# A change to a kernel

A Trainium2 kernel in Tile. Each change is traced through the code before it is run; then its result is given, and at the end why.

## The inputs

From the reference program:

~~~python
D_MODEL = 1024
BATCH = 1
SEQ = 256
DEPTH = 2
CTX_LEN = 256
GRID_W = 64
HEAD_DIM = 64
N_MOD = 9
D_FF = 2816
EPS = 1e-6
NEG_INF = -1e30
NA_HEADS = 4
NA_WIN_H_MAX = 8
NA_WIN_W = 16
NA_QCB = 16
NA_KCB = 32
NA_WIDTH = NA_HEADS * HEAD_DIM
POOL_WINDOWS = (2, 4, 8, 16)
POOL_GROUPS = 4
POOL_WIDTH = 256
POOL_GC = POOL_WIDTH // POOL_GROUPS
GQA_Q_HEADS = 8
GQA_KV_HEADS = 2
GQA_GROUP = GQA_Q_HEADS // GQA_KV_HEADS
GQA_QB = 128
GQA_Q_WIDTH = GQA_Q_HEADS * HEAD_DIM
GQA_KV_WIDTH = GQA_KV_HEADS * HEAD_DIM
ROPE_THETA = 10000.0
OFF_A_Q = 0
OFF_A_K = OFF_A_Q + NA_WIDTH
OFF_A_V = OFF_A_K + NA_WIDTH
OFF_B_U = OFF_A_V + NA_WIDTH
OFF_C_Q = OFF_B_U + POOL_WIDTH
OFF_C_K = OFF_C_Q + GQA_Q_WIDTH
OFF_C_V = OFF_C_K + GQA_KV_WIDTH
D_IN = OFF_C_V + GQA_KV_WIDTH
D_MIX = NA_WIDTH + POOL_WIDTH + GQA_Q_WIDTH
kernel_name = 'hybrid_na_pool_gqa_macaron_dit'
_drawn_inputs = setup_inputs
def setup_inputs(seed: int = 0) -> dict:
    key = jax.random.key(seed)
    ks = jax.random.split(key, 20)
    nrm = jax.random.normal
    f32 = jnp.float32
    return {
        'x': nrm(ks[0], (BATCH, SEQ, D_MODEL), f32),
        'c': nrm(ks[1], (BATCH, D_MODEL), f32),
        'ctx': nrm(ks[2], (BATCH, CTX_LEN, D_MODEL), f32),
        'c_ctx': nrm(ks[3], (D_MODEL,), f32),
        'w_ada': nrm(ks[4], (DEPTH, D_MODEL, N_MOD * D_MODEL), f32) * D_MODEL ** -0.5,
        'b_ada': nrm(ks[5], (DEPTH, N_MOD * D_MODEL), f32) * 0.02,
        'norm_g': 1.0 + 0.05 * nrm(ks[6], (DEPTH, 3, D_MODEL), f32),
        'ffn1_up': nrm(ks[7], (DEPTH, D_MODEL, 2 * D_FF), f32) * D_MODEL ** -0.5,
        'ffn1_down': nrm(ks[8], (DEPTH, D_FF, D_MODEL), f32) * D_FF ** -0.5,
        'ffn2_up': nrm(ks[9], (DEPTH, D_MODEL, 2 * D_FF), f32) * D_MODEL ** -0.5,
        'ffn2_down': nrm(ks[10], (DEPTH, D_FF, D_MODEL), f32) * D_FF ** -0.5,
        'w_in': nrm(ks[11], (DEPTH, D_MODEL, D_IN), f32) * D_MODEL ** -0.5,
        'w_out': nrm(ks[12], (DEPTH, D_MIX, D_MODEL), f32) * D_MIX ** -0.5,
        'na_rpb': nrm(ks[13], (DEPTH, NA_HEADS, 2 * NA_WIN_H_MAX - 1, 2 * NA_WIN_W - 1), f32) * 0.1,
        'pool_w': nrm(ks[14], (DEPTH, POOL_GROUPS, POOL_GC, POOL_GC), f32) * POOL_GC ** -0.5,
        'pool_scale': 1.0 + 0.1 * nrm(ks[15], (DEPTH, POOL_WIDTH), f32),
        'q_norm_g': 1.0 + 0.05 * nrm(ks[16], (DEPTH, HEAD_DIM), f32),
        'k_norm_g': 1.0 + 0.05 * nrm(ks[17], (DEPTH, HEAD_DIM), f32),
        'final_g': 1.0 + 0.05 * nrm(ks[18], (D_MODEL,), f32),
    }
def setup_inputs(seed=0):
    import zlib
    import numpy as np
    out = dict(_drawn_inputs(seed))
    spreads = {}
    factors = {'na_rpb': 8.0, 'q_norm_g': 8.0, 'k_norm_g': 8.0}
    for name, (base, spread) in spreads.items():
        noise = np.random.default_rng([zlib.crc32(name.encode()), seed]).standard_normal(out[name].shape)
        drawn = base * np.exp(spread * noise) if base else spread * noise
        out[name] = __import__('jax').numpy.asarray(drawn.astype(out[name].dtype))
    for name, factor in factors.items():
        out[name] = (out[name] * factor).astype(out[name].dtype)
    return out
~~~

## The kernel

This version passes the check below. Parts that the changes do not touch are left out, as marked.

~~~python
from contextlib import ExitStack
import numpy as np
import concourse.bass as bass
import concourse.tile as tile
from concourse import mybir
from concourse._compat import with_exitstack
F32 = mybir.dt.float32
F32R = mybir.dt.float32r
I32 = mybir.dt.int32
AF = mybir.ActivationFunctionType
ALU = mybir.AluOpType
AX = mybir.AxisListType
D = 1024
KD = 8
TX = 256
NT = 512
DFF = 2816
NEG = -1.0e30
EPS = 1e-6
RSQRT_MAGIC = 1597463007.0
FPARTS = [(0, 8), (8, 8), (16, 6)]
RAW_BUFS = 3
T2K = 10
W_BUFS = 7
@with_exitstack
def dit_kernel(
# ... lines 27 to 33 left out
):
    nc = tc.nc
    PSUM = bass.MemoryType.PSUM
    const = ctx.enter_context(tc.tile_pool(name="const", bufs=1))
    rawp = ctx.enter_context(tc.tile_pool(name="rawp", bufs=RAW_BUFS))
    wp = ctx.enter_context(tc.tile_pool(name="wp", bufs=W_BUFS))
    actp = ctx.enter_context(tc.tile_pool(name="actp", bufs=2))
    tmp = ctx.enter_context(tc.tile_pool(name="tmp", bufs=3))
    small = ctx.enter_context(tc.tile_pool(name="small", bufs=3))
    dramp = ctx.enter_context(tc.tile_pool(name="dramp", bufs=1, space=bass.MemoryType.DRAM))
    ps_mm = ctx.enter_context(tc.tile_pool(name="ps_mm", bufs=5, space=PSUM))
    ps_aux = ctx.enter_context(tc.tile_pool(name="ps_aux", bufs=2, space=PSUM))
    ps_ada = ctx.enter_context(tc.tile_pool(name="ps_ada", bufs=1, space=PSUM))
    PE, ACT, DVE, POOL, SP = nc.tensor, nc.scalar, nc.vector, nc.gpsimd, nc.sync
    hT = const.tile([128, KD, NT], F32, name="hT")
    ident = const.tile([128, 128], F32, name="ident")
    rot = const.tile([128, 128], F32, name="rot")
    rope = const.tile([128, 2, TX], F32, name="rope")
    mask = const.tile([128, 64], mybir.dt.uint32, name="mask")
    ones = const.tile([128, 1], F32, name="ones")
    hind = const.tile([128, 2], F32, name="hind")
    colsA = const.tile([128, 128], F32, name="colsA")
    colsB = const.tile([128, 96], F32, name="colsB")
    sc = const.tile([128, KD, 32], F32, name="sc")
    modT = const.tile([128, 144, 2], F32, name="modT")
    gsc = const.tile([128, 6, KD, 2], F32, name="gsc")
    hgt = const.tile([128, 4, KD, 2], F32, name="hgt")
    bm = const.tile([128, 2048], F32, name="bm")
    pwbd = const.tile([128, 2, 128], F32, name="pwbd")
    def mm_bank(dt=F32):
        return ps_mm.tile([128, 512], dt, tag="mm", name="mm")
    def aux_bank():
        return ps_aux.tile([128, 512], F32, tag="aux", name="aux")
    pending = []
    clock = [0.0]
    def later(us, fn):
        pending.append([clock[0] + us, fn])
    def tick(us):
        clock[0] += us
        while True:
            ready = [p for p in pending if p[0] <= clock[0]]
            if not ready:
                return
            p = min(ready, key=lambda q: q[0])
            pending.remove(p)
            p[1]()
    def flush():
        while pending:
            p = min(pending, key=lambda q: q[0])
            pending.remove(p)
            p[1]()
    stream = []
    st = {"load": 0, "raws": 0, "split": 0, "out": 0}
    slots = {}
    def add_main(src3, shape, splits):
        stream.append(("main", src3, shape, splits))
    def add_ada(g, k):
        stream.append(("ada", g, k))
    def emit_load():
        item = stream[st["load"]]
        raw = rawp.tile([128, 2048], F32, tag="raw", name="raw")
# ... lines 95 to 116 left out
    def loads():
        while raw_wants and st["raws"] < RAW_BUFS:
            st["raws"] += 1
            raw_wants.pop(0)()
        while st["load"] < len(stream) and st["raws"] < RAW_BUFS:
            emit_load()
    ada_ps = {}
    def ada_quantum(g, k, raw):
        if k == 0:
            ada_ps[g] = ps_ada.tile([128, 512], F32, tag="ada", name="ada")
        ps = ada_ps[g]
        for j in range(4):
            PE.matmul(out=ps[32 * j:32 * j + 32, :], lhsT=sc[:, k, :], rhs=raw[:, j * 512:(j + 1) * 512],
                      start=(k == 0), stop=(k == KD - 1))
        st["raws"] -= 1
        loads()
        if k == KD - 1:
            ada_finish(g)
    def ada_finish(g):
        ps = ada_ps.pop(g)
        sb = tmp.tile([128, 512], F32, tag="t2k", bufs=T2K, name="adasb")
        ACT.copy(out=sb, in_=ps)
# ... lines 139 to 156 left out
    def derived(l, mod):
        sl = modT[:, l * 72 + mod * 8:l * 72 + mod * 8 + 8, :]
        i = mod // 3
        if mod % 3 == 1:
            o = 72 + (l * 3 + i) * 8
            DVE.scalar_tensor_tensor(
                out=gsc[:, l * 3 + i], in0=sl, scalar=1.0,
                in1=colsA[:, o:o + 8, None].to_broadcast([128, 8, 2]), op0=ALU.add, op1=ALU.mult)
        elif mod in (2, 8):
            DVE.tensor_scalar(out=hgt[:, l * 2 + (mod == 8)], in0=sl, scalar1=0.5, scalar2=None, op0=ALU.mult)
    def next_main():
        while st["split"] < len(stream) and stream[st["split"]][0] == "ada" and ("raw", st["split"]) in slots:
            _, g, k = stream[st["split"]]
            raw = slots.pop(("raw", st["split"]))
            later(0.0, lambda g=g, k=k, raw=raw: ada_quantum(g, k, raw))
            st["split"] += 1
        return ("raw", st["split"]) in slots and stream[st["split"]][0] == "main"
    def emit_split():
# ... lines 175 to 178 left out
        _, src, shape, splits = stream[i]
# ... lines 180 to 182 left out
        sl = splits[j](v)
        n0, n1 = sl.shape[1], sl.shape[2]
        w = wp.tile([128, 2, 1024], F32R, tag="w", name="w")
        wh = w[:, 0, 0:n0 * n1].rearrange("p (a b) -> p a b", a=n0)
        wl = w[:, 1, 0:n0 * n1].rearrange("p (a b) -> p a b", a=n0)
        ACT.copy(out=wh, in_=sl)
        DVE.tensor_tensor(out=wl, in0=sl, in1=wh.bitcast(F32), op=ALU.subtract)
# ... lines 190 to 202 left out
    def pump():
        while st["out"] < st["look"] and next_main():
            emit_split()
    def take():
        while st["nslot"] <= st["take"]:
            emit_split()
        s = slots.pop(("w", st["take"]))
        st["take"] += 1
        return s
    def done(n=1):
        st["out"] -= n
        pump()
    MM = {512: 0.2138, 256: 0.1079}
    def mm3(ps, pairs, n, start, stop):
        last = len(pairs) - 1
        for i, ((wh, wl), (ah, al)) in enumerate(pairs):
            PE.matmul(out=ps, lhsT=wh, rhs=ah, start=start and i == 0, stop=False)
            PE.matmul(out=ps, lhsT=wh, rhs=al, start=False, stop=False)
            PE.matmul(out=ps, lhsT=wl, rhs=ah, start=False, stop=stop and i == last)
            tick(3 * MM[n])
    def wcol(slot, k, j):
        return slot[0][:, k, j * 128:(j + 1) * 128], slot[1][:, k, j * 128:(j + 1) * 128]
    def acol(a, k, lo, hi):
        return a[:, 0, k, lo:hi], a[:, 1, k, lo:hi]
    accs = {}
    def acc_chunk(v, k):
        cols = slice(v * TX, v * TX + TX)
        sq = tmp.tile([128, TX], F32, tag="sq", bufs=2, name="sq")
        if k == 0:
            accs[v] = tmp.tile([128, TX], F32, tag=f"acc{v}", bufs=1, name="acc")
            ACT.activation(out=accs[v], in_=hT[:, k, cols], func=AF.Square)
        else:
            ACT.activation(out=sq, in_=hT[:, k, cols], func=AF.Square)
            DVE.tensor_tensor(out=accs[v], in0=accs[v], in1=sq, op=ALU.add)
    def rsqrt(v, n, shape, scale):
        vv = small.tile([128, 40], F32, tag="rs_v", name="rs_v")[:, 0:n].rearrange(*shape) if shape else small.tile([128, 40], F32, tag="rs_v", name="rs_v")[:, 0:n]
        y = small.tile([128, 40], F32, tag="rs_y", name="rs_y")
        t = small.tile([128, 40], F32, tag="rs_t", name="rs_t")
        yf, tf = y[:, 0:n], t[:, 0:n]
        DVE.tensor_scalar(out=vv, in0=v, scalar1=scale, scalar2=EPS, op0=ALU.mult, op1=ALU.add)
        DVE.tensor_scalar(out=yf.bitcast(I32), in0=vv.bitcast(I32), scalar1=-0.5, scalar2=RSQRT_MAGIC, op0=ALU.mult, op1=ALU.add)
        for _ in range(3):
            DVE.scalar_tensor_tensor(out=tf, in0=yf, scalar=-0.5, in1=yf, op0=ALU.mult, op1=ALU.mult)
            DVE.tensor_tensor(out=tf, in0=tf, in1=vv, op=ALU.mult)
            DVE.scalar_tensor_tensor(out=yf, in0=tf, scalar=1.5, in1=yf, op0=ALU.add, op1=ALU.mult)
        return yf
    rstds = {}
    def stat(v):
        ps = aux_bank()
        for tb in range(2):
            PE.matmul(out=ps[:, tb:tb + 1], lhsT=accs[v][:, tb * 128:(tb + 1) * 128], rhs=ones, start=True, stop=True)
        rstds[v] = rsqrt(ps[:, 0:2], 2, None, 1.0 / D)
    def apply(v, i, a):
        rb = aux_bank()
        for tb in range(2):
            PE.matmul(out=rb[:, tb * 128:(tb + 1) * 128], lhsT=rstds[v][:, tb:tb + 1].to_broadcast([128, 128]), rhs=ident, start=True, stop=True)
        cols = slice(v * TX, v * TX + TX)
        l, n = divmod(i, 3)
        def low(k, t):
            ah, al = acol(a, k, v * TX, v * TX + TX)
            sh = modT[:, l * 72 + 3 * n * 8 + k, v:v + 1]
            DVE.scalar_tensor_tensor(out=al, in0=t, scalar=sh, in1=ah.bitcast(F32), op0=ALU.add, op1=ALU.subtract)
        prev = None
        for k in range(KD):
            t = tmp.tile([128, TX], F32, tag="nt", bufs=3, name="nt")
            DVE.scalar_tensor_tensor(out=t, in0=hT[:, k, cols], scalar=gsc[:, i, k, v:v + 1], in1=rb[:, 0:TX], op0=ALU.mult, op1=ALU.mult)
            ACT.activation(out=acol(a, k, v * TX, v * TX + TX)[0], in_=t, func=AF.Identity, bias=modT[:, l * 72 + 3 * n * 8 + k, v:v + 1])
            if prev:
                low(*prev)
            prev = (k, t)
        low(*prev)
    def act_tile(dt=F32R):
        t = actp.tile([128, 8192], dt, tag="act", name="act")
        return t.rearrange("p (s k t) -> p s k t", s=2, k=KD)
    def resid(ps, k, v, gate):
        cols = slice(v * TX, v * TX + TX)
        DVE.scalar_tensor_tensor(out=hT[:, k, cols], in0=ps, scalar=gate[:, k, v:v + 1], in1=hT[:, k, cols], op0=ALU.mult, op1=ALU.add)
    def halves(both):
        return (0, 1) if both else (0,)
    def proj_out(src, kl, ppair, gate, both, final, after):
        nsl = 2 // ppair
        for dp in range(4 if not final else 2):
            sl = [take() for _ in range(nsl)]
            n = NT if both else TX
            pss = [mm_bank() for _ in range(2)]
            for k in range(kl):
                for j in range(2):
                    s = sl[j // ppair]
                    mm3(pss[j][:, 0:n], [(wcol(s, k, j % ppair), src(k, 0, n))], n, k == 0, k == kl - 1)
            for j in range(2):
                for v in halves(both):
                    resid(pss[j][:, v * TX:v * TX + TX], 2 * dp + j, v, gate)
                    if final:
                        acc_chunk(v, 2 * dp + j)
            done(nsl)
        if not final:
            return
        sls = [[take() for _ in range(nsl)] for dp in range(2)]
        for v in halves(both):
            for dp in range(2):
                ps = mm_bank()
                for j in range(2):
                    s = sls[dp][j // ppair]
                    mm3(ps[:, j * TX:(j + 1) * TX], [(wcol(s, k, j % ppair), src(k, v * TX, v * TX + TX)) for k in range(kl)], TX, True, True)
                    if v == (1 if both else 0) and (ppair == 1 or j == 1):
                        done(1)
                for j in range(2):
                    resid(ps[:, j * TX:(j + 1) * TX], 4 + 2 * dp + j, v, gate)
                    acc_chunk(v, 4 + 2 * dp + j)
            after(v)
    def boundary(i):
        a = {}
        def after(v):
            def go():
                if "t" not in a:
                    a["t"] = act_tile()
                apply(v, i, a["t"])
            later(2.0, lambda: stat(v))
            later(4.5, go)
        return a, after
    def up_evac(pa, pb, g, m, nm, lo, hi):
        shp = "p (m t) -> p m t"
        n = nm * (hi - lo)
        s = tmp.tile([128, 512], F32, tag="t2k", bufs=T2K, name="sil")
        u = tmp.tile([128, 512], F32, tag="t2k", bufs=T2K, name="gf")
        ACT.activation(out=s[:, 0:n], in_=pa[:, 0:n], func=AF.Silu)
        def rest():
            DVE.tensor_tensor(out=u[:, 0:n], in0=s[:, 0:n], in1=pb[:, 0:n], op=ALU.mult)
            uv = u[:, 0:n].rearrange(shp, m=nm)
            gh, gl = g[:, 0, m:m + nm, lo:hi], g[:, 1, m:m + nm, lo:hi]
            ACT.copy(out=gh, in_=uv)
            DVE.tensor_tensor(out=gl, in0=uv, in1=gh.bitcast(F32), op=ALU.subtract)
        return rest
    def ffn(a, gate, both, after, split_first, prep=None):
        n = NT if both else TX
        for pi, (f0, nf) in enumerate(FPARTS):
            if pi == 1 and prep:
                prep()
            g = act_tile()
            m = 0
            if pi == 0 and split_first:
                sl = [take() for _ in range(4)]
                for v in halves(both):
                    lo, hi = v * TX, v * TX + TX
                    pa, pb = mm_bank(), mm_bank()
                    for j in range(2):
                        for w, ps in ((0, pa), (1, pb)):
                            mm3(ps[:, j * TX:(j + 1) * TX], [(wcol(sl[2 * j + w], k, 0), acol(a["t"], k, lo, hi)) for k in range(KD)], TX, True, True)
                            if v == (1 if both else 0):
                                done(1)
                    up_evac(pa, pb, g, 0, 2, lo, hi)()
                m = 2
            while m < nf:
                pa, pb = mm_bank(), mm_bank()
                s = take()
                mm3(pa[:, 0:n], [(wcol(s, k, 0), acol(a["t"], k, 0, n)) for k in range(KD)], n, True, True)
                rest = up_evac(pa, pb, g, m, 1, 0, n)
                done()
                s = take()
                mm3(pb[:, 0:n], [(wcol(s, k, 0), acol(a["t"], k, 0, n)) for k in range(KD)], n, True, True)
                rest()
                done()
                m += 1
            proj_out(lambda k, lo, hi, g=g: acol(g, k, lo, hi), nf, 1, gate, both, pi == 2, after)
    def ffn_stream(up, down, ada=()):
        ada = list(ada)
        c0 = lambda v: v[:, :, 0:128]
        c1 = lambda v: v[:, :, 128:256]
        def fill():
            if ada:
                add_ada(*ada.pop(0))
        for f0, nf in FPARTS:
            for m in range(0, nf, 2):
                f = (f0 + m) * 128
                for j in range(2):
                    fj = f + j * 128
                    srcs = [up[:, o + fj:o + fj + 128].rearrange("(k p) f -> p k f", p=128) for o in (0, DFF)]
                    add_main(srcs, (KD, 256), [c0, c1])
                    fill()
            for dp in range(4):
                add_main(down[f0 * 128:(f0 + nf) * 128, dp * 256:(dp + 1) * 256].rearrange("(k p) d -> p k d", p=128), (nf, 256), [c0, c1])
        while ada:
            fill()
    def attn_stream(l, ada=()):
        ada = list(ada)
        w = w_in[l]
        c0 = lambda v: v[:, :, 0:128]
        c1 = lambda v: v[:, :, 128:256]
        k0 = lambda v: v[:, 0:4, :]
        k1 = lambda v: v[:, 4:8, :]
        def blk(lo):
            return w[:, lo:lo + 256].rearrange("(k p) f -> p k f", p=128)
        def fill():
            if ada:
                add_ada(*ada.pop(0))
        add_main(blk(256), (KD, 256), [c0, c1])
        fill()
        add_main(blk(1536), (KD, 256), [c0, c1])
        fill()
        add_main(blk(0), (KD, 256), [c0, c1])
        fill()
        add_main(blk(512), (KD, 256), [k0, k1])
# ... lines 405 to 418 left out
    def attn_prep(l):
# ... lines 420 to 424 left out
        tab = dramp.tile([4, 64, 465], F32, tag="tab", name="tab")
        POOL.dma_start(out=tab, in_=bass.AP(tensor=na_rpb.tensor, offset=l * 4 * 465, ap=[[465, 4], [0, 64], [1, 465]]))
        def go():
            braw = rawp.tile([128, 2048], F32, tag="raw", name="braw")
            bv = braw.rearrange("p (t h k) -> p t h k", t=2, h=4)
            for r in range(4):
                for h in range(4):
                    src = bass.AP(tensor=tab.tensor, offset=tab.offset + h * 64 * 465 + (7 - r) * 31 + 15, ap=[[464, 64], [31, 4], [1, 64]])
                    POOL.dma_start(out=bv[64 * (r % 2):64 * (r % 2) + 64, r // 2, h, :].rearrange("p (a b) -> p a b", a=4), in_=src)
            def ready():
                DVE.copy_predicated(
                    out=bm.rearrange("p (t k) -> p t k", k=64),
                    mask=mask[:, None, :].to_broadcast([128, 32, 64]),
                    data=braw.rearrange("p (t k) -> p t k", k=64))
                st["raws"] -= 1
                loads()
            later(15.0, ready)
        raw_wants.append(go)
    pms = {}
    def pool_prep():
        def go():
            pms["t"] = rawp.tile([128, 2048], F32, tag="raw", name="pm")
            POOL.dma_start(out=pms["t"].rearrange("p (b g t) -> p b g t", b=2, g=4), in_=k_pool.rearrange("(b p) g t -> p b g t", p=128))
        raw_wants.append(go)
    qng = lambda l: colsB[:, 92 + l:93 + l]
    kng = lambda l: colsB[:, 94 + l:95 + l]
    def attention(l, a, both):
        nx = NT if both else TX
        B = actp.tile([128, 8192], F32, tag="act", name="qkv")
        o0 = [0]
        def carve(n, pat, **kw):
            r = B[:, o0[0]:o0[0] + n].rearrange(pat, **kw)
            o0[0] += n
            return r
        qa = carve(1024, "p (c t) -> p c t", c=2)
        ka = carve(1024, "p (c t) -> p c t", c=2)
        va = carve(1024, "p (b f) -> p b f", b=4)
        u = carve(1024, "p (b f) -> p b f", b=4)
        qc = carve(2048, "p (c t) -> p c t", c=4)
        kc = carve(512, "p t -> p t")
        vc = carve(512, "p (b f) -> p b f", b=4)
        vcT = carve(512, "p t -> p t")
        A = a["t"]
        pool_prep()
        bmv = bm.rearrange("p (t h k) -> p t h k", t=2, h=4)
        sl = [take() for _ in range(4)]
        def k_post():
            pst = aux_bank()
            for tb in range(4):
                PE.matmul(out=pst[:, tb * 2:tb * 2 + 2], lhsT=ksq[:, tb * 128:(tb + 1) * 128], rhs=hind, start=True, stop=True)
            rk = rsqrt(pst[:, 0:8], 8, None, 1.0 / 64)
            rotate(kc[:, 0:TX].rearrange("p (c t) -> p c t", c=1), 1)
            rkb = small.tile([128, 4, 128], F32, tag="rkb", bufs=1, name="rkb")
            DVE.tensor_copy(
                out=rkb.rearrange("p b (h d) -> p (b h) d", h=2),
                in_=rk[:, :, None].to_broadcast([128, 8, 64]))
            def fin():
                rb = aux_bank()
                for tb in range(4):
                    PE.matmul(out=rb[:, tb * 128:(tb + 1) * 128], lhsT=rkb[:, tb, :], rhs=ident, start=True, stop=True)
                DVE.tensor_tensor(out=kc, in0=kc, in1=rb, op=ALU.mult)
                vt = aux_bank()
                for tb in range(4):
                    PE.transpose(vt[:, tb * 128:(tb + 1) * 128], vcT[:, tb * 128:(tb + 1) * 128], ident)
                ACT.copy(out=vc.rearrange("p b f -> p (b f)"), in_=vt)
            later(3.0, fin)
        def rotate(q, n):
            rp = aux_bank()
            rv = rp[:, 0:n * TX].rearrange("p (c t) -> p c t", c=n)
            for i in range(n):
                PE.matmul(out=rv[:, i, :], lhsT=rot, rhs=q[:, i, :], start=True, stop=True)
            t = tmp.tile([128, 512], F32, tag="t2k", bufs=T2K, name="rot_t")
            tv = t[:, 0:n * TX].rearrange("p (c t) -> p c t", c=n)
            DVE.tensor_tensor(out=tv, in0=rv, in1=rope[:, 1:2, :].to_broadcast([128, n, TX]), op=ALU.mult)
            POOL.tensor_tensor(out=q, in0=q, in1=rope[:, 0:1, :].to_broadcast([128, n, TX]), op=ALU.mult)
            DVE.tensor_tensor(out=q, in0=q, in1=tv, op=ALU.add)
        ksq = tmp.tile([128, 512], F32, tag="t2k", bufs=T2K, name="ksq")
        for v in (0, 1):
            lo, hi = v * TX, v * TX + TX
            for b in range(2):
                ps = mm_bank()
                for j in range(2):
                    mm3(ps[:, j * TX:(j + 1) * TX], [(wcol(sl[2 * b + j], k, 0), acol(A, k, lo, hi)) for k in range(KD)], TX, True, True)
                    if v == 1:
                        done(1)
                if b == 0:
                    ACT.copy(out=ka[:, :, lo:hi], in_=ps.rearrange("p (c t) -> p c t", c=2))
                else:
                    ACT.activation(out=kc[:, lo:hi], in_=ps[:, 0:TX], func=AF.Copy, scale=kng(l))
                    ACT.activation(out=ksq[:, lo:hi], in_=ps[:, 0:TX], func=AF.Square)
                    ACT.copy(out=vcT[:, lo:hi], in_=ps[:, TX:NT])
        later(1.5, k_post)
        for j in range(2):
            s = take()
            ps = mm_bank()
            mm3(ps[:, 0:nx], [(wcol(s, k, 0), acol(A, k, 0, nx)) for k in range(KD)], nx, True, True)
            ACT.activation(out=qa[:, j, 0:nx], in_=ps[:, 0:nx], func=AF.Copy, scale=0.125)
            done()
        def token_major(dst, nb):
            s0, s1 = take(), take()
            for tb in range(nb):
                ps = mm_bank()
                pairs = []
                for k in range(KD):
                    s = s0 if k < 4 else s1
                    pairs.append((acol(A, k, tb * 128, tb * 128 + 128), (s[0][:, k % 4, :], s[1][:, k % 4, :])))
                mm3(ps[:, 0:TX], pairs, TX, True, True)
                (ACT.copy if tb % 2 else DVE.tensor_copy)(out=dst[:, tb, :], in_=ps[:, 0:TX])
            done(2)
        token_major(va, 4)
        nb = nx // 128
        token_major(u, nb)
        O = [None]
        rq8 = small.tile([128, 40], F32, tag="rq8", bufs=1, name="rq8")
        PT = {}
        def rows(kind, h):
            if kind == "na":
                return 64 * (h % 2), qa[:, h // 2], ka[:, h // 2]
            return 64 * (h // 4), qc[:, h % 4], kc
        def scores(br, kind, hs, t):
            S = [mm_bank() for _ in hs]
            for tt in ((t,) if br == "x" else (0, 1)):
                for i, h in enumerate(hs):
                    p0, q, k = rows(kind, h)
                    q0 = tt * 128 + (0 if br == "x" else TX)
                    PE.matmul(out=S[i] if br == "x" else S[i][:, tt * TX:(tt + 1) * TX], lhsT=q[p0:p0 + 64, q0:q0 + 128],
                              rhs=k[p0:p0 + 64, (0 if br == "x" else TX):NT], start=True, stop=True)
            tick(0.9)
            return [soft(br, kind, h, t, S[i]) for i, h in enumerate(hs)]
        def soft(br, kind, h, t, S):
            n = 1 if br == "x" else 2
            w = 512 // n
            nm = small.tile([128, 8], F32, tag="nm", bufs=6, name="nm")
            P = tmp.tile([128, 512], F32, tag="t2k", bufs=T2K, name="P")
# ... lines 559 to 568 left out
            def norm():
                DVE.reciprocal(out=nm[:, 4:4 + n], in_=nm[:, 2:2 + n])
                for i in range(n):
                    DVE.tensor_scalar(out=P[:, i * w:(i + 1) * w], in0=P[:, i * w:(i + 1) * w], scalar1=nm[:, 4 + i:5 + i], scalar2=None, op0=ALU.mult)
            return P, norm
        evn = [0]
        def flip(br, kind, hs, t, Ps):
            nkb = 4 if br == "x" else 2
            for h, (P, _) in zip(hs, Ps):
                key = (br, kind, h // 2)
                if key not in PT:
                    PT[key] = [wp.tile([128, 2, nkb, TX], F32, tag="w", name="PT"), 0]
# ... lines 581 to 614 left out
        qst = mm_bank()
        st["look"] = 3
        for j in range(2):
            sl = [take(), take()]
            for i in range(2):
                cchunk = 2 * j + i
                ps = mm_bank()
                wq = [s.rearrange("p (k t) c -> p k (t c)", t=2) for s in sl[i]]
                prs = [((wq[0][:, k], wq[1][:, k]), acol(A, k, 0, nx)) for k in range(KD)]
                mm3(ps[:, 0:nx], prs, nx, True, True)
                done()
                ACT.activation(out=qc[:, cchunk, 0:nx], in_=ps[:, 0:nx], func=AF.Copy, scale=qng(l))
                sq = tmp.tile([128, 512], F32, tag="t2k", bufs=T2K, name="qsq")
                ACT.activation(out=sq[:, 0:nx], in_=ps[:, 0:nx], func=AF.Square)
                def qstat(sq=sq, cchunk=cchunk):
                    for tb in range(nb):
                        o = tb * 8 + cchunk
                        PE.matmul(out=qst[:, o:o + 5:4], lhsT=sq[:, tb * 128:(tb + 1) * 128], rhs=hind, start=True, stop=True)
                later(1.5, qstat)
            later(2.0, lambda j=j: rotate(qc[:, 2 * j:2 * j + 2, 0:TX], 2))
        O[0] = act_tile()
        OT = O[0]
        def rq_ready():
            rq = rsqrt(qst[:, 0:nb * 8], nb * 8, None, 1.0 / 64)
            DVE.tensor_scalar(out=rq8[:, 0:nb * 8], in0=rq, scalar1=0.125, scalar2=None, op0=ALU.mult)
        later(2.5, rq_ready)
        pmv = pms.pop("t").rearrange("p (b g t) -> p b g t", b=2, g=4)
        def pool(v):
            ps = mm_bank()
            pv_ = ps.rearrange("p (c t) -> p c t", c=2)
            for g in range(4):
                r0 = 64 * (g % 2)
                for tb in range(2):
                    PE.matmul(out=pv_[r0:r0 + 64, g // 2, :], lhsT=u[:, 2 * v + tb, g * 64:(g + 1) * 64], rhs=pmv[:, tb, g, :], start=(tb == 0), stop=(tb == 1))
            tick(2.0)
            y = tmp.tile([128, 512], F32, tag="t2k", bufs=T2K, name="y")
            ACT.copy(out=y, in_=ps)
            def fin():
                ps2 = mm_bank()
                for ch in range(2):
                    PE.matmul(out=ps2[:, ch * TX:(ch + 1) * TX], lhsT=pwbd[:, ch, :], rhs=y[:, ch * TX:(ch + 1) * TX], start=True, stop=True)
                for ch in range(2):
                    s = colsB[:, 88 + 2 * l + ch:89 + 2 * l + ch]
                    oh, ol = acol(OT, 2 + ch, v * TX, v * TX + TX)
                    ACT.activation(out=oh, in_=ps2[:, ch * TX:(ch + 1) * TX], func=AF.Copy, scale=s)
                    DVE.scalar_tensor_tensor(out=ol, in0=ps2[:, ch * TX:(ch + 1) * TX], scalar=s, in1=oh.bitcast(F32), op0=ALU.mult, op1=ALU.subtract)
# ... lines 661 to 667 left out
        def settle(entry):
            for _, norm in entry[1]:
                norm()
# ... lines 671 to 692 left out
        return OT
    def w_out_phase(l, O, both, after):
        gate = modT[:, l * 72 + 40:l * 72 + 48, :]
        pump()
        proj_out(lambda k, lo, hi: acol(O, k, lo, hi), 4, 2, gate, both, False, None)
        tick(0.0)
        flush_now()
        proj_out(lambda k, lo, hi: acol(O, 4 + k, lo, hi), 4, 2, gate, both, True, after)
    def flush_now():
        flush()
# ... lines 703 to 711 left out
    with tc.manual_schedule():
        rowsA = tmp.tile([128, 512], F32, tag="t2k", bufs=T2K, name="rowsA")[:, 0:128]
        rowsB = tmp.tile([128, 512], F32, tag="t2k", bufs=T2K, name="rowsB")[:, 0:128]
# ... lines 715 to 726 left out
        xin = actp.tile([128, 8192], F32, tag="act", name="xin")
# ... lines 728 to 736 left out
        pa = aux_bank()
        PE.transpose(pa[:, 0:128], rowsA, ident)
        DVE.tensor_copy(out=colsA, in_=pa[:, 0:128])
        ACT.activation(out=sc[:, :, 0], in_=colsA[:, 120:128], func=AF.Silu)
        pb = aux_bank()
        PE.transpose(pb[:, 0:96], rowsB[0:96, :], ident[0:96, 0:96])
        DVE.tensor_copy(out=colsB, in_=pb[:, 0:96])
        ACT.activation(out=sc[:, :, 1], in_=colsB[:, 72:80], func=AF.Silu)
        def load_pair(v, k2):
            ps = mm_bank()
            for j in range(2):
                for b in range(2):
                    PE.transpose(ps[:, j * TX + b * 128:j * TX + (b + 1) * 128], xv[:, 2 * v + b, (2 * k2 + j) * 128:(2 * k2 + j + 1) * 128], ident)
            DVE.tensor_copy(out=hT[:, 2 * k2:2 * k2 + 2, v * TX:v * TX + TX], in_=ps.rearrange("p (c t) -> p c t", c=2))
            for j in range(2):
                acc_chunk(v, 2 * k2 + j)
        def first_ada(n):
            for _ in range(n):
                _, g, k = stream[st["split"]]
                raw = slots.pop(("raw", st["split"]))
                st["split"] += 1
                ada_quantum(g, k, raw)
        for k2 in range(4):
            load_pair(0, k2)
        first_ada(2)
        stat(0)
        first_ada(6)
        for b in range(2):
# ... lines 765 to 768 left out
        a = {"t": act_tile()}
        st["look"] = 2
        pump()
        apply(0, 0, a["t"])
        st["look"] = W_BUFS - 1
        pump()
        def ctx_half():
            for k2 in range(4):
                load_pair(1, k2)
            stat(1)
            later(0.5, lambda: apply(1, 0, a["t"]))
        later(4.0, ctx_half)
        for l in range(2):
            both = l == 0
            nxt, after = boundary(3 * l + 1)
            ffn(a, hgt[:, 2 * l], True, after, True, lambda l=l: attn_prep(l))
            O = attention(l, nxt, both)
            nxt2, after2 = boundary(3 * l + 2)
            w_out_phase(l, O, both, after2)
            if not both:
                flush()
            if l == 0:
                a, after3 = boundary(3)
                ffn(nxt2, hgt[:, 1], True, after3, True)
            else:
                ffn(nxt2, hgt[:, 3], False, lambda v: None, True)
        flush()
        ps = aux_bank()
        for tb in range(2):
            PE.matmul(out=ps[:, tb:tb + 1], lhsT=accs[0][:, tb * 128:(tb + 1) * 128], rhs=ones, start=True, stop=True)
        rf = rsqrt(ps[:, 0:2], 2, None, 1.0 / D)
        res = actp.tile([128, 8192], F32, tag="act", name="res")
        rv = res[:, 0:2048].rearrange("p (b d) -> p b d", b=2)
        gv = res[:, 2048:4096].rearrange("p (k t) -> p k t", k=KD)
        for k in range(KD):
            ACT.activation(out=gv[:, k, :], in_=hT[:, k, 0:TX], func=AF.Copy, scale=colsB[:, 80 + k:81 + k])
        for hd in range(2):
            for b in range(2):
                ps = mm_bank()
                for j in range(4):
                    PE.transpose(ps[:, j * 128:(j + 1) * 128], gv[:, 4 * hd + j, b * 128:(b + 1) * 128], ident)
                DVE.tensor_scalar(out=rv[:, b, hd * 512:(hd + 1) * 512], in0=ps, scalar1=rf[:, b:b + 1], scalar2=None, op0=ALU.mult)
                SP.dma_start(out=out[0, b * 128:(b + 1) * 128, hd * 512:(hd + 1) * 512], in_=rv[:, b, hd * 512:(hd + 1) * 512])
def _constants():
# ... lines 813 to 838 left out
_INS = ['x', 'c', 'ctx', 'c_ctx', 'w_ada', 'b_ada', 'norm_g', 'ffn1_up', 'ffn1_down', 'ffn2_up', 'ffn2_down',
        'w_in', 'w_out', 'na_rpb', 'pool_w', 'pool_scale', 'q_norm_g', 'k_norm_g', 'final_g']
_CONST = ['k_ident', 'k_rot', 'k_rope', 'k_mask', 'k_pool']
_OUTS = [((1, 256, 1024), 'float32')]
def kernel(**inputs):
# ... lines 844 to 848 left out
    for name in _INS + _CONST:
        a = np.ascontiguousarray(inputs[name] if name in inputs else consts[name])
        arrays[f"in_{name}_dram"] = a
        args.append(nc.dram_tensor(f"in_{name}_dram", a.shape, mybir.dt.from_np(a.dtype), kind="ExternalInput").ap())
    for i, (shape, dtype) in enumerate(_OUTS):
        dt = mybir.dt.from_np(np.dtype(dtype))
        args.append(nc.dram_tensor(f"out_{i}_dram", shape, dt, kind="ExternalOutput").ap())
# ... lines 856 to 861 left out
~~~

## The check

Each version is built for the chip and then run in the instruction-level simulator with its race detector on. The run must end, and the outputs must be finite and agree with the reference within bounds. A version can fail by a data race, a semaphore race, a deadlock, NaN or inf, wrong values, a read of memory that it has not written, or a refusal by the build. The simulator fills memory that was never written with NaN and refuses most reads of bytes that still belong to an earlier tile. Tile gives a tile its slot at its first write; tiles of one tag take their slots in the order in which the code first writes them, while other ready work may be reordered; a deadlock over slots is found when the kernel is built.

## Change 1, to the kernel above

~~~diff
--- before.py
+++ after.py
@@ -17,10 +17,10 @@
 DFF = 2816
 NEG = -1.0e30
 EPS = 1e-6
-RSQRT_MAGIC = 1597463007.0
+RSQRT_MAGIC = 1597463007.0 - 4194304.0
 FPARTS = [(0, 8), (8, 8), (16, 6)]
 RAW_BUFS = 3
-T2K = 10
+T2K = 9
 W_BUFS = 7
 @with_exitstack
 def dit_kernel(
@@ -226,51 +226,64 @@
         return a[:, 0, k, lo:hi], a[:, 1, k, lo:hi]
     accs = {}
     def acc_chunk(v, k):
-        cols = slice(v * TX, v * TX + TX)
-        sq = tmp.tile([128, TX], F32, tag="sq", bufs=2, name="sq")
+        src = hT[:, k, v * TX:v * TX + TX]
+        terms = accs.setdefault(v, [])
         if k == 0:
-            accs[v] = tmp.tile([128, TX], F32, tag=f"acc{v}", bufs=1, name="acc")
-            ACT.activation(out=accs[v], in_=hT[:, k, cols], func=AF.Square)
+            terms.clear()
+        first = len(terms) == 0
+        tag, nb = (f"acc{v}", 1) if first else ("sq", 4)
+        sq = tmp.tile([128, TX], F32, tag=tag, bufs=nb, name="sq")
+        ACT.activation(out=sq, in_=src, func=AF.Square)
+        if first or k >= KD - 2:
+            terms.append(sq)
         else:
-            ACT.activation(out=sq, in_=hT[:, k, cols], func=AF.Square)
-            DVE.tensor_tensor(out=accs[v], in0=accs[v], in1=sq, op=ALU.add)
-    def rsqrt(v, n, shape, scale):
-        vv = small.tile([128, 40], F32, tag="rs_v", name="rs_v")[:, 0:n].rearrange(*shape) if shape else small.tile([128, 40], F32, tag="rs_v", name="rs_v")[:, 0:n]
-        y = small.tile([128, 40], F32, tag="rs_y", name="rs_y")
-        t = small.tile([128, 40], F32, tag="rs_t", name="rs_t")
-        yf, tf = y[:, 0:n], t[:, 0:n]
-        DVE.tensor_scalar(out=vv, in0=v, scalar1=scale, scalar2=EPS, op0=ALU.mult, op1=ALU.add)
-        DVE.tensor_scalar(out=yf.bitcast(I32), in0=vv.bitcast(I32), scalar1=-0.5, scalar2=RSQRT_MAGIC, op0=ALU.mult, op1=ALU.add)
+            DVE.tensor_tensor(out=terms[0], in0=terms[0], in1=sq, op=ALU.add)
+    def rsqrt(ps, n, scale):
+        vv = small.tile([128, 40], F32, tag="rs_v", name="rs_v")[:, 0:n]
+        y = small.tile([128, 40], F32, tag="rs_y", name="rs_y")[:, 0:n]
+        t = small.tile([128, 40], F32, tag="rs_t", name="rs_t")[:, 0:n]
+        DVE.tensor_scalar(out=vv, in0=ps, scalar1=0.5 * scale, scalar2=0.5 * EPS, op0=ALU.mult, op1=ALU.add)
+        DVE.tensor_scalar(out=y.bitcast(I32), in0=vv.bitcast(I32), scalar1=-0.5, scalar2=RSQRT_MAGIC, op0=ALU.mult, op1=ALU.add)
         for _ in range(3):
-            DVE.scalar_tensor_tensor(out=tf, in0=yf, scalar=-0.5, in1=yf, op0=ALU.mult, op1=ALU.mult)
-            DVE.tensor_tensor(out=tf, in0=tf, in1=vv, op=ALU.mult)
-            DVE.scalar_tensor_tensor(out=yf, in0=tf, scalar=1.5, in1=yf, op0=ALU.add, op1=ALU.mult)
-        return yf
+            if n <= 2:
+                for j in range(n):
+                    DVE.scalar_tensor_tensor(out=t[:, j:j + 1], in0=y[:, j:j + 1], scalar=vv[:, j:j + 1], in1=y[:, j:j + 1], op0=ALU.mult, op1=ALU.mult)
+            else:
+                DVE.tensor_tensor(out=t, in0=y, in1=y, op=ALU.mult)
+                DVE.tensor_tensor(out=t, in0=t, in1=vv, op=ALU.mult)
+            DVE.scalar_tensor_tensor(out=y, in0=t, scalar=1.5, in1=y, op0=ALU.subtract, op1=ALU.mult, reverse0=True)
+        return y
     rstds = {}
     def stat(v):
         ps = aux_bank()
+        terms = accs[v]
         for tb in range(2):
-            PE.matmul(out=ps[:, tb:tb + 1], lhsT=accs[v][:, tb * 128:(tb + 1) * 128], rhs=ones, start=True, stop=True)
-        rstds[v] = rsqrt(ps[:, 0:2], 2, None, 1.0 / D)
-    def apply(v, i, a):
+            for i, s in enumerate(terms):
+                PE.matmul(out=ps[:, tb:tb + 1], lhsT=s[:, tb * 128:(tb + 1) * 128], rhs=ones, start=(i == 0), stop=(i == len(terms) - 1))
+        rstds[v] = rsqrt(ps[:, 0:2], 2, 1.0 / D)
+    def apply(v, i, a, pace=0.0):
         rb = aux_bank()
         for tb in range(2):
             PE.matmul(out=rb[:, tb * 128:(tb + 1) * 128], lhsT=rstds[v][:, tb:tb + 1].to_broadcast([128, 128]), rhs=ident, start=True, stop=True)
         cols = slice(v * TX, v * TX + TX)
         l, n = divmod(i, 3)
-        def low(k, t):
+        ts = {}
+        def low(k):
             ah, al = acol(a, k, v * TX, v * TX + TX)
             sh = modT[:, l * 72 + 3 * n * 8 + k, v:v + 1]
-            DVE.scalar_tensor_tensor(out=al, in0=t, scalar=sh, in1=ah.bitcast(F32), op0=ALU.add, op1=ALU.subtract)
-        prev = None
-        for k in range(KD):
-            t = tmp.tile([128, TX], F32, tag="nt", bufs=3, name="nt")
-            DVE.scalar_tensor_tensor(out=t, in0=hT[:, k, cols], scalar=gsc[:, i, k, v:v + 1], in1=rb[:, 0:TX], op0=ALU.mult, op1=ALU.mult)
-            ACT.activation(out=acol(a, k, v * TX, v * TX + TX)[0], in_=t, func=AF.Identity, bias=modT[:, l * 72 + 3 * n * 8 + k, v:v + 1])
-            if prev:
-                low(*prev)
-            prev = (k, t)
-        low(*prev)
+            DVE.scalar_tensor_tensor(out=al, in0=ts.pop(k), scalar=sh, in1=ah.bitcast(F32), op0=ALU.add, op1=ALU.subtract)
+        def step(k):
+            if k < KD:
+                t = ts[k] = tmp.tile([128, TX], F32, tag="nt", bufs=3, name="nt")
+                DVE.scalar_tensor_tensor(out=t, in0=hT[:, k, cols], scalar=gsc[:, i, k, v:v + 1], in1=rb[:, 0:TX], op0=ALU.mult, op1=ALU.mult)
+                ACT.activation(out=acol(a, k, v * TX, v * TX + TX)[0], in_=t, func=AF.Identity, bias=modT[:, l * 72 + 3 * n * 8 + k, v:v + 1])
+            if k:
+                low(k - 1)
+        for k in range(KD + 1):
+            if pace and k:
+                later(pace * k, lambda k=k: step(k))
+            else:
+                step(k)
     def act_tile(dt=F32R):
         t = actp.tile([128, 8192], dt, tag="act", name="act")
         return t.rearrange("p (s k t) -> p s k t", s=2, k=KD)
@@ -280,35 +293,33 @@
     def halves(both):
         return (0, 1) if both else (0,)
     def proj_out(src, kl, ppair, gate, both, final, after):
-        nsl = 2 // ppair
-        for dp in range(4 if not final else 2):
-            sl = [take() for _ in range(nsl)]
-            n = NT if both else TX
-            pss = [mm_bank() for _ in range(2)]
+        n = NT if both else TX
+        nsl = KD // ppair
+        for i in range(nsl - 2 if final else nsl):
+            s = take()
+            pss = [mm_bank() for _ in range(ppair)]
             for k in range(kl):
-                for j in range(2):
-                    s = sl[j // ppair]
-                    mm3(pss[j][:, 0:n], [(wcol(s, k, j % ppair), src(k, 0, n))], n, k == 0, k == kl - 1)
-            for j in range(2):
+                for j in range(ppair):
+                    mm3(pss[j][:, 0:n], [(wcol(s, k, j), src(k, 0, n))], n, k == 0, k == kl - 1)
+            for j in range(ppair):
                 for v in halves(both):
-                    resid(pss[j][:, v * TX:v * TX + TX], 2 * dp + j, v, gate)
+                    resid(pss[j][:, v * TX:v * TX + TX], ppair * i + j, v, gate)
                     if final:
-                        acc_chunk(v, 2 * dp + j)
-            done(nsl)
+                        acc_chunk(v, ppair * i + j)
+            done()
         if not final:
             return
-        sls = [[take() for _ in range(nsl)] for dp in range(2)]
+        sl = [take() for _ in range(2)]
         for v in halves(both):
-            for dp in range(2):
-                ps = mm_bank()
-                for j in range(2):
-                    s = sls[dp][j // ppair]
-                    mm3(ps[:, j * TX:(j + 1) * TX], [(wcol(s, k, j % ppair), src(k, v * TX, v * TX + TX)) for k in range(kl)], TX, True, True)
-                    if v == (1 if both else 0) and (ppair == 1 or j == 1):
-                        done(1)
-                for j in range(2):
-                    resid(ps[:, j * TX:(j + 1) * TX], 4 + 2 * dp + j, v, gate)
-                    acc_chunk(v, 4 + 2 * dp + j)
+            for i in range(2):
+                for j in range(ppair):
+                    ch = ppair * (nsl - 2 + i) + j
+                    ps = mm_bank()
+                    mm3(ps[:, 0:TX], [(wcol(sl[i], k, j), src(k, v * TX, v * TX + TX)) for k in range(kl)], TX, True, True)
+                    resid(ps[:, 0:TX], ch, v, gate)
+                    acc_chunk(v, ch)
+                if v == halves(both)[-1]:
+                    done()
             after(v)
     def boundary(i):
         a = {}
@@ -316,10 +327,20 @@
             def go():
                 if "t" not in a:
                     a["t"] = act_tile()
-                apply(v, i, a["t"])
-            later(2.0, lambda: stat(v))
-            later(4.5, go)
+                apply(v, i, a["t"], 0.8)
+            later(1.1, lambda: stat(v))
+            later(3.3, go)
         return a, after
+    def by_halves(sl, a, both, evac):
+        for v in halves(both):
+            pss = [mm_bank(), mm_bank()]
+            for k in range(KD):
+                for j in range(2):
+                    for b in range(2):
+                        mm3(pss[b][:, j * TX:(j + 1) * TX], [(wcol(sl[b][j], k, 0), acol(a, k, v * TX, v * TX + TX))], TX, k == 0 and j == 0, k == KD - 1 and j == 1)
+            if v == halves(both)[-1]:
+                done(4)
+            evac(v, pss)
     def up_evac(pa, pb, g, m, nm, lo, hi):
         shp = "p (m t) -> p m t"
         n = nm * (hi - lo)
@@ -342,15 +363,7 @@
             m = 0
             if pi == 0 and split_first:
                 sl = [take() for _ in range(4)]
-                for v in halves(both):
-                    lo, hi = v * TX, v * TX + TX
-                    pa, pb = mm_bank(), mm_bank()
-                    for j in range(2):
-                        for w, ps in ((0, pa), (1, pb)):
-                            mm3(ps[:, j * TX:(j + 1) * TX], [(wcol(sl[2 * j + w], k, 0), acol(a["t"], k, lo, hi)) for k in range(KD)], TX, True, True)
-                            if v == (1 if both else 0):
-                                done(1)
-                    up_evac(pa, pb, g, 0, 2, lo, hi)()
+                by_halves((sl[0::2], sl[1::2]), a["t"], both, lambda v, pss: up_evac(pss[0], pss[1], g, 0, 2, v * TX, v * TX + TX)())
                 m = 2
             while m < nf:
                 pa, pb = mm_bank(), mm_bank()
@@ -472,7 +485,7 @@
             pst = aux_bank()
             for tb in range(4):
                 PE.matmul(out=pst[:, tb * 2:tb * 2 + 2], lhsT=ksq[:, tb * 128:(tb + 1) * 128], rhs=hind, start=True, stop=True)
-            rk = rsqrt(pst[:, 0:8], 8, None, 1.0 / 64)
+            rk = rsqrt(pst[:, 0:8], 8, 1.0 / 64)
             rotate(kc[:, 0:TX].rearrange("p (c t) -> p c t", c=1), 1)
             rkb = small.tile([128, 4, 128], F32, tag="rkb", bufs=1, name="rkb")
             DVE.tensor_copy(
@@ -499,20 +512,13 @@
             POOL.tensor_tensor(out=q, in0=q, in1=rope[:, 0:1, :].to_broadcast([128, n, TX]), op=ALU.mult)
             DVE.tensor_tensor(out=q, in0=q, in1=tv, op=ALU.add)
         ksq = tmp.tile([128, 512], F32, tag="t2k", bufs=T2K, name="ksq")
-        for v in (0, 1):
+        def evac_k(v, pss):
             lo, hi = v * TX, v * TX + TX
-            for b in range(2):
-                ps = mm_bank()
-                for j in range(2):
-                    mm3(ps[:, j * TX:(j + 1) * TX], [(wcol(sl[2 * b + j], k, 0), acol(A, k, lo, hi)) for k in range(KD)], TX, True, True)
-                    if v == 1:
-                        done(1)
-                if b == 0:
-                    ACT.copy(out=ka[:, :, lo:hi], in_=ps.rearrange("p (c t) -> p c t", c=2))
-                else:
-                    ACT.activation(out=kc[:, lo:hi], in_=ps[:, 0:TX], func=AF.Copy, scale=kng(l))
-                    ACT.activation(out=ksq[:, lo:hi], in_=ps[:, 0:TX], func=AF.Square)
-                    ACT.copy(out=vcT[:, lo:hi], in_=ps[:, TX:NT])
+            ACT.copy(out=ka[:, :, lo:hi], in_=pss[0].rearrange("p (c t) -> p c t", c=2))
+            ACT.activation(out=kc[:, lo:hi], in_=pss[1][:, 0:TX], func=AF.Copy, scale=kng(l))
+            ACT.activation(out=ksq[:, lo:hi], in_=pss[1][:, 0:TX], func=AF.Square)
+            ACT.copy(out=vcT[:, lo:hi], in_=pss[1][:, TX:NT])
+        by_halves((sl[0:2], sl[2:4]), A, True, evac_k)
         later(1.5, k_post)
         for j in range(2):
             s = take()
@@ -635,7 +641,7 @@
         O[0] = act_tile()
         OT = O[0]
         def rq_ready():
-            rq = rsqrt(qst[:, 0:nb * 8], nb * 8, None, 1.0 / 64)
+            rq = rsqrt(qst[:, 0:nb * 8], nb * 8, 1.0 / 64)
             DVE.tensor_scalar(out=rq8[:, 0:nb * 8], in0=rq, scalar1=0.125, scalar2=None, op0=ALU.mult)
         later(2.5, rq_ready)
         pmv = pms.pop("t").rearrange("p (b g t) -> p b g t", b=2, g=4)
@@ -793,10 +799,8 @@
             else:
                 ffn(nxt2, hgt[:, 3], False, lambda v: None, True)
         flush()
-        ps = aux_bank()
-        for tb in range(2):
-            PE.matmul(out=ps[:, tb:tb + 1], lhsT=accs[0][:, tb * 128:(tb + 1) * 128], rhs=ones, start=True, stop=True)
-        rf = rsqrt(ps[:, 0:2], 2, None, 1.0 / D)
+        stat(0)
+        rf = rstds[0]
         res = actp.tile([128, 8192], F32, tag="act", name="res")
         rv = res[:, 0:2048].rearrange("p (b d) -> p b d", b=2)
         gv = res[:, 2048:4096].rearrange("p (k t) -> p k t", k=KD)
~~~

### Trace

1. The diff in order.
   - `RSQRT_MAGIC` drops by 4194304, and `T2K` goes from 10 to 9 slots of tag "t2k".
   - `acc_chunk` keeps a list per v: tag `acc{v}` (1 slot) plus "sq" (now 4 slots).
   - `rsqrt` has a new signature and works on half of v.
   - `stat` sums the listed tiles in one aux bank.
   - `apply` gains `pace`; its steps go through `later`.
   - `proj_out` handles one slot per trip, and only the last two slots are done by halves.
   - `boundary` changes its delays to 1.1 and 3.3, with pace 0.8.
   - `by_halves` is new: two mm banks, k outermost, and one start per bank.
   - `ffn` and `attention` call `by_halves`, with `evac_k` for the latter.
   - The tail uses `stat(0)` and `rstds[0]`.

2. `rsqrt` arithmetic. With vv = v/2 the exponent field is one lower, so the bits fall by 2^23. Times -0.5 this adds 2^22 = 4194304, which the new magic takes away, so the seed is unchanged. The step y·(1.5 − vv·y·y) is the same Newton step. `op0=ALU.subtract, reverse0=True` reads as 1.5 − t. For n = 2, t[:, j] = (y·vv_j)·y with a `[128, 1]` scalar, which is a pointer operand as VectorE takes it. The values hold.

3. `acc_chunk` and "sq". Chunks 0 to 5 end in `terms[0]`; chunks 6 and 7 stay as separate tiles. Do held tiles exceed 4? In the last part of `proj_out` the first writes run v0 k6, v0 k7, v1 k6, v1 k7, four in all. The next "sq" write comes at a later residual phase, after both `stat` calls have been issued. In `load_pair`, `stat(0)` precedes the context half. Four slots suffice. Space: "sq" grows by 2 × 1 KiB and "t2k" falls by one 2 KiB slot, a net of zero.

4. `stat` in PSUM. Per tb the matmuls form one group of three with start on i = 0. The second tb's start clears bits over the bank, but column 0 is already complete and data is not cleared. The Trainium skill's PSUM page says that only bits go. Column tb is correct.

5. `by_halves` in PSUM. Does the second column half accumulate on old data? For k = 0 the order is (j0,b0), (j0,b1), (j1,b0), (j1,b1). The start at j0 clears the whole bank's bits and sets columns 0:256. At j1, columns 256:512 have clear bits, so the first matmul overwrites and sets them; later ones add. This is the idiom on the PSUM page of the Trainium skill: first_mm only on the first matmul in the bank, with disjoint columns. The slot mapping also agrees: `sl[0::2]` gives slots 0 and 2 to pa, as `sl[2 * j + w]` did, and `sl[0:2], sl[2:4]` is `sl[2 * b + j]`.

6. `proj_out` indices. With ppair 1, nsl = 8: trips 0 to 5 write chunks 0 to 5, and the last two write 6 and 7. With ppair 2, nsl = 4: trips 0 and 1 write 0 to 3, and the last two write 4 to 7. One `done()` follows each slot. Coverage is complete.

7. `apply` under pace. Question: is every activation byte written, in code order, before `by_halves` reads it? `step(0)` runs inside `go` and writes only the high half of k = 0. The low half of k is written by `step(k + 1)` through `if k: low(k - 1)`, so low(0) waits for `later(0.8, ...)`. The answer depends on the clock, which only `tick` advances.

8. Clock at the end of the first `ffn` (l = 0, `pi == 2`, nf = 6, ppair 1, both). Set zero at `after(0)`: stat(0) is due at 1.1 and go at 3.3. The v = 1 half then runs two `mm3` calls of 6 pairs at n = 256, each pair ticking 3 × 0.1079 = 0.3237.
   - Tick 10: 3.237, go not due.
   - Tick 11: 3.5607, `go` runs, the act tile is made, and step(0) writes the high half of k = 0. step(1) is queued for 3.5607 + 0.8 = 4.3607.
   - Tick 12: 3.8844, the v = 1 half ends, and `after(1)` queues stat(1) at 4.98 and go at 7.18.

9. Next is `attention(l, nxt, both)`. `A = a["t"]` exists. `pool_prep`, `take` and `ksq` contain no printed tick (`emit_split` has left-out lines). `by_halves((sl[0:2], sl[2:4]), A, True, evac_k)` begins at 3.8844 with v = 0, k = 0:
   - `PE.matmul(out=ps, lhsT=wh, rhs=ah, ...)` reads a high half that is written.
   - `PE.matmul(out=ps, lhsT=wh, rhs=al, ...)` reads `a[:, 1, 0, 0:256]`, whose only writer is `low(0)`, not yet emitted.
   - Tick 13: 4.2081, below 4.3607, so the second `mm3` (j0,b1) reads the same bytes too.
   - Tick 14: 4.5318, step(1) runs, and low(0) is emitted after those reads.
   
   Tile derives its ordering from the order of the emitted code, so it orders the late write behind the two reads instead of ahead of them. The slot is one of the two "act" slots, used earlier by other tiles, and the new tile's low part has no write. The first pass after the FFN therefore reads bytes never written under this tile.

10. Is it only k = 0? k = 1 is first read at 3.8844 + 4 × 0.3237 = 5.1792; step(2) is due at 5.1607 and fires at that very tick, before the read. k = 7 is read near 12.95 while step(8) is due at 9.96. For v = 1, go runs at about 7.45 and step(8) at 13.85, while reads start at 14.24. So only low(0) of v = 0 is missed.

11. The other boundaries. After `w_out_phase` of l = 0 the half takes 16 ticks, 5.18 per v, so go (3.56) and step(1) (4.36) both precede the read; in l = 1 there is no v = 1 half, and `flush()` runs them before the read. The `boundary(3)` case after the second FFN of l = 0 has kl = 6 again and repeats the fault of step 9. The initial `apply(0, 0, ...)` has pace 0 and writes everything at once.

12. `T2K = 9` and the tail. `stat(0)` after the last `ffn` reads `accs[0]`, filled through `acc_chunk(0, 7)`, and `rf` is that y tile. The attention lines that hold P tiles are partly left out, so the slot count there cannot be closed; nothing printed shows a cycle.

13. Weighing. The arithmetic, PSUM flags and indices hold. The missed low(0) is fixed by the trace-time clock, so it occurs on every schedule, at the start of attention in layer 0. The forecast is a read of activation bytes that the new tile has not written and that may still belong to the slot's earlier tile. NaN or wrong values would only follow from that read.

Verdict before the run: it reads memory that it has not written, or goes out of bounds (chance of passing: 6 in 100).

### Result

The version read memory that it had not written, or went out of bounds.

~~~text
RuntimeError: Attempt to read data for sbuf tensor act_2906 (id: 270) accessed memory that's potentially conflicting with
  - act_271 (line 288, id: 47)
~~~

## Trying a fix

Step 9 found it: `act_2906` is the tile whose low(0) comes too late; `act_271` (line 288, `act_tile`) is the slot's earlier owner. The repair must emit low(0) inside `go`. Patching `apply` covers boundaries 1, 3 and 4, all entered after kl = 6.

~~~diff
--- before.py
+++ after.py
@@ -281,5 +281,5 @@
                 low(k - 1)
         for k in range(KD + 1):
-            if pace and k:
+            if pace and k > 1:
                 later(pace * k, lambda k=k: step(k))
             else:
~~~

`go` now emits step(0) and step(1), so low(0) exists at 3.5607, before the read at 3.8844. low(1) still comes at 5.1792, just before its read: a thin but fixed margin. Three "nt" slots hold: at most one waiting tile of the other v joins the two inside `go`, provided freed slots are reused in any order. What remains is a second fault, hidden by this one, in values or in left-out lines. Chance of passing: 86 in 100.

The patched version passed the check.

The pass confirms the patch under the simulator only; it was not run on a chip. It cures the fault by emitting the missing low half before its reads, and gives up the 0.8 pacing of `step(1)`. "The repair must emit low(0) inside `go`" is too narrow: any emission before the read at 3.8844 serves. Later low halves still depend on the clock; a shorter preceding half could expose them.

## Why change 1 failed

The rule comes from the checker: most reads of bytes that still belong to an earlier tile, such as these matmuls', are refused before the new tile writes them. Before the change, `apply` emitted all eight k at once, and the 24 ticks of the v = 1 half (7.77) exceeded the delay of 4.5.

A run on the chip would go wrong too: the code puts the write after the reads, so the matmuls take the old tile's low part. How far the output would be off was not run.

The trace in hindsight. The forecast was right. Steps 7 to 9 decided it. The recount agrees, including step 10's 5.1607 against 5.1792.

Step 3 is false in one part: its order of "sq" writes in the last part of `proj_out` holds for ppair 1 only. With ppair 2, in `w_out_phase`, that part writes k4 to k7 of each v, eight first writes when both halves run. Its conclusion stands: `stat(0)`, due at 1.1, is emitted at tick 4 (1.2948), ahead of the first "sq" write of v = 1, and the k4 and k5 tiles are free after their add.

Step 11 names a second place, `boundary(3)`, but leaves out `boundary(4)`, also after an FFN with nf = 6. The patched version covers both, since all three go through `apply`.

The result confirms the earlier tile that step 13 only allowed for. The patched version keeps `T2K = 9`, four "sq" slots and `reverse0=True`, which settles steps 12, 3 and 2 for the simulator. Step 9 relied on no tick in the left-out lines of `emit_split`; step 12 left the P tiles open.

To carry over. Where a change spreads a producer's emission over a trace-time clock, count the ticks up to the consumer's first read of each piece, the low half included, for the shortest preceding phase.
